# A change to a kernel

A Trainium2 kernel in raw Bass. Each change is traced through the code before it is run; then its result is given, and at the end why.

## The inputs

From the reference program:

~~~python
D_MODEL = 2048
BATCH = 1
SEQ = 256
DEPTH = 1
A_HEADS = 16
A_HEAD_DIM = 128
A_PATTERNS = ((128, 1), (512, 4), (2048, 16))
A_BLOCK = 128
A_WIDTH = A_HEADS * A_HEAD_DIM
B_HEADS = 16
Q_LORA = 512
KV_LORA = 512
QK_NOPE = 128
QK_ROPE = 64
V_HEAD = 128
ROPE_THETA = 10000.0
Q_BLOCK = 128
N_KEYS = 128
N_EXPERTS = N_KEYS * N_KEYS
PEER_HEADS = 8
PEER_QDIM = 256
PEER_TOPK = 16
PEER_CHUNK = 128
LN_EPS = 1e-5
RMS_EPS = 1e-6
ALPHA = (2.0 * DEPTH) ** 0.25
BETA = (8.0 * DEPTH) ** -0.25
NEG = -1e30
IN_SIZES = (A_WIDTH, A_WIDTH, A_WIDTH, Q_LORA, KV_LORA, QK_ROPE, 2 * D_MODEL)
IN_WIDTH = sum(IN_SIZES)
IN_SPLITS = tuple(int(v) for v in np.cumsum(IN_SIZES)[:-1])
kernel_name = 'hybrid_dilated_mla_peer_deepnorm'
~~~

The reference program's inputs, by name, type and shape:

~~~text
x: float32 [1, 256, 2048]
w_in: float32 [1, 2048, 11328]
b_gates: float32 [1, 4096]
a_w_out: float32 [1, 2048, 2048]
mla_q_norm: float32 [1, 512]
mla_w_uq: float32 [1, 512, 3072]
mla_kv_norm: float32 [1, 512]
mla_w_ukv: float32 [1, 512, 4096]
mla_w_out: float32 [1, 2048, 2048]
w_out: float32 [1, 2048, 2048]
ln1_g: float32 [1, 2048]
ln1_b: float32 [1, 2048]
peer_w_query: float32 [1, 2048, 2048]
peer_sub_keys_1: float32 [1, 128, 128]
peer_sub_keys_2: float32 [1, 128, 128]
peer_expert_down: float32 [1, 16384, 2048]
peer_expert_up: float32 [1, 16384, 2048]
ln2_g: float32 [1, 2048]
ln2_b: float32 [1, 2048]
~~~

## The kernel

This version passes the check below. Parts that the changes do not touch are left out, as marked.

~~~python
import math
from contextlib import ExitStack
import numpy as np
import concourse.bass as bass
from concourse import mybir
F32 = mybir.dt.float32
F32R = mybir.dt.float32r
U32 = mybir.dt.uint32
ALU = mybir.AluOpType
ACT = mybir.ActivationFunctionType
AX_X = mybir.AxisListType.X
P = 128
T = 256
TT = T // P
D = 2048
KD = D // P
HEADS = 16
LORA = 512
KL = LORA // P
ROPE = 64
NOPE = 128
NKEYS = 128
PEER_HEADS = 8
TOPK = 16
# ... lines 25 to 38 left out
T_WQ = T_WO + KD
T_DN = T_WQ + KD
T_UP = T_DN + NKEYS
N_TILES = T_UP + NKEYS
HALF = 1024
WIDE = 384
UNITS = PEER_HEADS * TT
BLANKS = NKEYS // 4
ROUTED = 16
DENSE = T - ROUTED
ROUTED_AT = P - ROUTED
GROUPS = P // ROUTED
COLUMNS = SLOTS // GROUPS
# ... lines 52 to 63 stand in the diff
C_ONE = C_ID + P
C_IOTA = C_ONE + P
C_SLOPE = C_IOTA + TOPK
C_TOKEN = C_SLOPE + HEADS
N_CONST = C_TOKEN + 16
S_BG, S_QN, S_KN, S_G1, S_B1 = 0, 2 * KD, 2 * KD + KL, 2 * KD + 2 * KL, 3 * KD + 2 * KL
N_SMALL = 4 * KD + 2 * KL + 8
class Tile:
    def __init__(self, const, i=0, step=0):
        self.const, self.i, self.step = const, i, step
        self.par = const % 2
        self.n = i * step + const if step else const
        self.pair = i * (step // 2) + const // 2 if step else const // 2
    def next(self):
        return Tile(self.const + 1, self.i, self.step)
    def half(self, hf):
        return self.n * 2 + hf
    def slot(self, hf):
        return 2 * self.par + hf
class Chain:
    def __init__(self, eng, sem):
        self.eng, self.sem, self.base, self.k = eng, sem, 0, 0
    def link(self, ins):
        ins.then_inc(self.sem, 1)
        self.k += 1
        self.eng.wait_ge(self.sem, self.base + self.k)
# ... lines 90 to 96 left out
def build(nc, stream, x_t, const_in, small_in, keys_t, ln2, rows_dram, y_out, a_dram, g_dram):
    ctx = ExitStack()
    def sb(name, shape, dt=F32, stack=ctx):
        return stack.enter_context(nc.sbuf_tensor(name, shape, dt))
    def sem(name):
        return ctx.enter_context(nc.semaphore(name))
    raw = sb("raw", [P, 4, HALF])
    w_first = sb("w_first", [P, 2, 2, HALF], F32R)
    sb("gap_w", [P, 32])
    w_second = sb("w_second", [P, 2, 2, HALF], F32R)
    w_hi = [(w_first, w_second)[s % 2][:, 0, s // 2, :] for s in range(4)]
    w_lo = [(w_first, w_second)[s % 2][:, 1, s // 2, :] for s in range(4)]
    small = sb("small", [P, N_SMALL])
# ... lines 110 to 117 stand in the diff
    mix_mem = ExitStack()
    b_hi = sb("b_hi", [P, KD, T], F32R, mix_mem)
    b_lo = sb("b_lo", [P, KD, T], F32R, mix_mem)
    gate_a = sb("gate_a", [P, KD, T], F32, mix_mem)
    gate_b = sb("gate_b", [P, KD, T], F32, mix_mem)
    lat = sb("lat", [P, 2 * KL, T], F32, mix_mem)
# ... lines 124 to 138 left out
    down_mem = ExitStack()
    qp = sb("qp", [P, KD, T], F32, down_mem)
    keys = sb("keys", [P, 2, NKEYS], F32, down_mem)
# ... lines 142 to 149 left out
    sc = sb("sc", [P, TT, 2 * PEER_HEADS, NKEYS], F32, down_mem)
    act4 = sb("act4", [P, 2, 4, T], F32, down_mem)
    work = sb("work", [P, TOPK * TOPK], F32, down_mem)
    cand = sb("cand", [P, TOPK * TOPK], F32, down_mem)
    pick = sb("pick", [P, 2, TOPK, TOPK], F32, down_mem)
    val = sb("val", [P, 3, TOPK], F32, down_mem)
    idx = sb("idx", [P, 3, TOPK], U32, down_mem)
    idx2 = sb("idx2", [P, 2, TOPK], U32, down_mem)
    idx_f = sb("idx_f", [P, 4, TOPK], F32, down_mem)
    slot = sb("slot", [P, 2, TOPK], F32, down_mem)
# ... lines 160 to 165 stand in the diff
    up_mem = ExitStack()
    a_in = sb("a_in", [P, 2, 4, T], F32, up_mem)
    g_in = sb("g_in", [P, 2, 4, T], F32, up_mem)
    m_f = sb("m_f", [P, 2, T], F32, up_mem)
    m_hi = sb("m_hi", [P, 2, T], F32R, up_mem)
    m_lo = sb("m_lo", [P, 2, T], F32R, up_mem)
# ... lines 172 to 179 left out
    ps = ctx.enter_context(nc.psum_tensor("ps", [P, 8 * 512], F32))
    acc = [ps[:, 0:1024], ps[:, 1024:2048]]
# ... lines 182 to 186 left out
    raw_in = [sem(f"raw_in{s}") for s in range(4)]
    hi_ready, lo_ready, half_used = sem("hi_ready"), sem("lo_ready"), sem("half_used")
    acc_free = [sem("acc_free0"), sem("acc_free1")]
    x_in, par_in, keys_in, ln2_in = [sem(f"x_in{q}") for q in range(4)], sem("par_in"), sem("keys_in"), sem("ln2_in")
    par_in2 = sem("par_in2")
    x_hi, x_lo, vt_ready, vt_mm, v_ready = sem("x_hi"), sem("x_lo"), sem("vt_ready"), sem("vt_mm"), sem("v_ready")
    eps_ok, sum_ready, u_ready = sem("eps_ok"), sem("sum_ready"), sem("u_ready")
    ev_q, ev_v = sem("ev_q"), sem("ev_v")
    s_ready, max_ready, p_ready, pn_ready = sem("s_ready"), sem("max_ready"), sem("p_ready"), sem("pn_ready")
    pt_ready, pts_ready, o_ready, o_hi, o_lo = sem("pt_ready"), sem("pts_ready"), sem("o_ready"), sem("o_hi"), sem("o_lo")
    sq_ready, ms_ready, var_ready, std_ready = sem("sq_ready"), sem("ms_ready"), sem("var_ready"), sem("std_ready")
    cn_ready, c_hi_r, c_lo_r, kr_ready, rope_q = sem("cn_ready"), sem("c_hi_r"), sem("c_lo_r"), sem("kr_ready"), sem("rope_q")
    mix_f, mix_hi, mix_lo = sem("mix_f"), sem("mix_hi"), sem("mix_lo")
    r_hi_r, r_lo_r, cols_hi, cols_lo = sem("r_hi_r"), sem("r_lo_r"), sem("cols_hi"), sem("cols_lo")
    csum_ready, gain_ready, q_ready, q_scaled, q_done = (
        sem("csum_ready"), sem("gain_ready"), sem("q_ready"), sem("q_scaled"), sem("q_done"))
    r_ready, mean_ready, cen_ready, csq_ready, cvar_ready = sem("r_ready"), sem("mean_ready"), sem("cen_ready"), sem("csq_ready"), sem("cvar_ready")
    h1_ready, h1_hi, h1_lo = sem("h1_ready"), sem("h1_hi"), sem("h1_lo")
    sc_mm, sc_ready, ht_mm, ht_ready = sem("sc_mm"), sem("sc_ready"), sem("ht_mm"), sem("ht_ready")
    a_out = [sem("a_out0"), sem("a_out1")]
    top_ready, gexp_ready, slots_ready = sem("top_ready"), sem("gexp_ready"), sem("slots_ready")
# ... lines 208 to 221 stand in the diff
    def list_col(k, h):
        return k % GROUPS, 2 * h + k // GROUPS
    r_sq = h1_n.rearrange("p t (q n) -> p (t q) n", q=2)
    q_s, k_s, qr_s = head[:, 0, :], head[:, 1, :], head[:, 3, :]
    v_s = head[:, 2, :].rearrange("p (b n) -> p b n", b=TT)
    g_view = g_dram.rearrange("(n j) p t -> n p j t", j=4)
# ... lines 228 to 243 left out
    def _(sp):
        def x_part(q):
            sp.dma_start(res[:, 4 * q:4 * q + 4, :], x_t[:, 4 * q:4 * q + 4, :]).then_inc(x_in[q], 16)
# ... lines 247 to 268 left out
    def _(pool):
        pool.wait_ge(x_in[3], 16)
        pool.dma_start(small[:], small_in).then_inc(par_in, 16)
# ... lines 272 to 282 left out
        for k in range(KD):
            pool.wait_ge(h1_lo, k + 1)
            ins = pool.tensor_scalar(res[:, k, :], res[:, k, :], small[:, S_B1 + k:S_B1 + k + 1], None, ALU.add)
            ins.then_inc(h1_ready, 1)
        pool.wait_ge(h1_lo, KD)
        pool.dma_start(ln2_s[:], ln2.partition_broadcast(P)).then_inc(ln2_in, 16)
        def loads(i, b):
            pool.dma_start(a_in[:, b], a_dram[i * 2 + b]).then_inc(ag_in[b], 16)
# ... lines 291 to 298 left out
        def scatter(tt, h, k):
            n = ROUTED_AT if tt else P
            j, c = list_col(k, h)
            pool.indirect_dma_start(out=g_cell, out_offset=bass.IndirectOffsetOnAxis(ap=lists[0:n, tt, 1, j, c:c + 1], axis=0),
                                    in_=lists[0:n, tt, 2, j, c:c + 1].bitcast(F32), in_offset=None,
                                    compute_op=ALU.add).then_inc(g_put[tt], 16)
# ... lines 305 to 309 left out
        def put_pair(c):
# ... lines 311 to 314 left out
            for c in (c, c + 1):
                pool.indirect_dma_start(out=g_cell, out_offset=bass.IndirectOffsetOnAxis(ap=routed[:, 1, c:c + 1], axis=0),
                                        in_=val_b[:, c:c + 1], in_offset=None, compute_op=ALU.add).then_inc(b_put, 16)
# ... lines 318 to 340 left out
        for b in range(2):
            pool.wait_ge(a_out[b], 32)
            loads(0, b)
        with pool.Fori(1, NKEYS // 8) as i:
            for b in range(2):
                pool.wait_ge(m_ready, i * 8 + (4 * b + 4))
                pool.wait_ge(a_out[b], i * 16 + 32)
                loads(i, b)
    @block.scalar
    def _(act):
        for b in range(2):
            act.sem_inc(acc_free[b], 1)
            act.sem_inc(a_out[b], 16)
        def hi(t, halves=(0, 1), moved=False):
            for hf in halves:
                act.wait_ge(raw_in[t.slot(hf)], t.pair * 16 + 16)
                act.wait_ge(half_used, t.half(hf) + 1)
                act.activation(weights(t, hf, moved)[0], raw[:, t.slot(hf), :], ACT.Copy).then_inc(hi_ready, 1)
        def done(t):
            act.wait_ge(half_used, t.half(1) + 1 + HALVES_FREE)
        def exps(a, with_sum):
# ... lines 362 to 365 left out
            act.activation(logit[:, 128:384], logit[:, 128:384], ACT.Exp, bias=stat[:, 1:2], **z).then_inc(p_ready, 1)
        def pt_copy(a):
            act.wait_ge(pt_ready, a + 1)
            act.activation(p_t[:], ps_p[:, 0:384], ACT.Copy).then_inc(pts_ready, 1)
        def out_hi(a, dst):
            act.wait_ge(o_ready, a + 1)
            act.activation(dst, ps_o[:, 0:T], ACT.Copy).then_inc(o_hi, 1)
        for q in range(4):
            act.wait_ge(x_in[q], 16)
            act.activation(a_hi[:, 4 * q:4 * q + 4, :], res[:, 4 * q:4 * q + 4, :], ACT.Copy).then_inc(x_hi, 1)
            if q in (0, 2):
                hi(Tile(0), (q // 2,))
        def v_copy(a):
            act.wait_ge(vt_mm, a + 1)
            act.activation(v_s, ps_m[:, 0:T].rearrange("p (b n) -> p b n", b=TT), ACT.Copy).then_inc(v_ready, 1)
        def head_a(h, first):
# ... lines 382 to 384 left out
            act.activation(q_s, acc[t.par][:, 0:T], ACT.Copy).then_inc(acc_free[t.par], 1)
# ... lines 386 to 390 left out
            act.activation(k_s, acc[t.par][:, 0:T], ACT.Copy).then_inc(acc_free[t.par], 1)
# ... lines 392 to 396 left out
            act.activation(v_t[:], acc[t.par][:, 0:T], ACT.Copy).then_inc(acc_free[t.par], 1)
# ... lines 398 to 403 left out
            act.activation(gate_a[:, h, :], acc[t.par][:, 0:T], ACT.Identity, bias=small[:, one(h)]).then_inc(acc_free[t.par], 1)
# ... lines 405 to 408 left out
        def squares(c):
            t = Tile(T_LAT + KL * c + KL - 1)
            act.wait_ge(acc_free[t.par], t.pair + 2)
# ... lines 412 to 416 left out
        def norm_hi(c):
            act.wait_ge(cn_ready, c + 1)
            act.activation(c_hi[:, KL * c:KL * c + KL, :], lat[:, KL * c:KL * c + KL, :], ACT.Copy).then_inc(c_hi_r, 1)
        for m in range(2 * KL):
            t = Tile(T_LAT + m)
            hi(t.next())
# ... lines 423 to 427 left out
            act.activation(lat[:, m, :], acc[t.par][:, 0:T], ACT.Copy).then_inc(acc_free[t.par], 1)
# ... lines 429 to 432 left out
        hi(Tile(T_LAT + 2 * KL + 1))
        norm_hi(0)
        hi(Tile(T_LAT + 2 * KL + 2))
        norm_root(1)
        def gates(i, b, first):
            t = Tile(T_GB + b, i, 2) if not first else Tile(T_GB + 2 * i + b)
            if not first or i or b:
                hi(t.next())
# ... lines 441 to 444 left out
            act.activation(gate_b[:, one(i * 2 + b), :], acc[t.par][:, 0:T].rearrange("p (o t) -> p o t", o=1), ACT.Sigmoid,
                           bias=small[:, one(i * 2 + (KD + b))]).then_inc(acc_free[t.par], 1)
# ... lines 447 to 452 left out
        def head_b(h, first, a):
            t = Tile(T_MLA, h, 2) if not first else Tile(T_MLA)
            hi(t.next())
# ... lines 456 to 458 left out
            A = acc[t.par]
            act.activation(q_s, A[:, 0:T], ACT.Copy).then_inc(ev_q, 1)
            act.activation(k_s, A[:, 512:512 + T], ACT.Copy)
            act.activation(v_t[:], A[:, 768:1024], ACT.Copy).then_inc(ev_v, 1)
            t = t.next()
            hi(t.next())
            if not first:
                out_hi(a - 1, a_hi[:, h - 1, :])
# ... lines 467 to 471 left out
        def mix(i, b, first):
            t = Tile(T_MO + b, i, 2) if not first else Tile(T_MO + b)
            hi(t.next())
            if first and b == 0:
                pt_copy(2 * HEADS - 1)
                out_hi(2 * HEADS - 1, a_hi[:, HEADS - 1, :])
            act.wait_ge(mix_f, i * 2 + (b + 1))
            act.activation(b_hi[:, i * 2 + b, :], lat[:, b, :], ACT.Copy).then_inc(mix_hi, 1)
# ... lines 480 to 486 left out
        act.activation(r_hi[:, :, T:T + 1], small[:, S_G1:S_G1 + KD].rearrange("p (k o) -> p k o", o=1), ACT.Copy)
        act.activation(r_hi[:, :, T + 1:T + 2], small[:, S_B1:S_B1 + KD].rearrange("p (k o) -> p k o", o=1), ACT.Copy).then_inc(cols_hi, 1)
        with act.Fori(0, KD // 2) as i:
            for b in range(2):
                t = Tile(T_WO + b, i, 2)
                hi(t.next())
                act.wait_ge(acc_free[t.par], t.pair + 2)
                act.activation(r_hi[:, one(i * 2 + b), 0:T], res[:, one(i * 2 + b), :], ACT.Copy,
                               scale=small[:, one(i * 2 + (S_G1 + b))]).then_inc(r_hi_r, 1)
        def square(q):
            act.wait_ge(cen_ready, q + 1)
            act.activation(r_sq[:, q, :].rearrange("p (a t) -> p a t", a=4), res[:, 4 * q:4 * q + 4, :], ACT.Square).then_inc(csq_ready, 1)
        def gains(b):
            t = Tile(T_WQ + b)
            done(t)
# ... lines 502 to 508 stand in the diff
        for b in range(KD):
            hi(Tile(T_WQ + b).next())
            if b == 0:
                square(0)
                square(1)
# ... lines 514 to 523 left out
        for k in h1_part(KD - 1):
            h1_high(k)
        for b in (KD - 1, KD):
            for j in q_part(b):
                q_shift(j)
        for g in range(8):
# ... lines 530 to 570 stand in the diff
                if last and b == 7:
                    break
                hi(t.next(), moved=not first or b > 0)
                n = i * 8 + b if not last else NKEYS - 8 + b
                m_high(n + 1, (b + 1) % 2)
        up_tiles(0, False, True)
        with act.Fori(1, NKEYS // 8 - 1) as i:
# ... lines 578 to 581 left out
        for tt in range(TT):
            act.wait_ge(nmean_ready, tt + 1)
            for c in range(4):
                act.activation(junk[:, c, :], y_s[:, tt, 512 * c:512 * c + 512], ACT.Square, bias=moment[:, tt, 0:1],
                               accum_out=squares_s[:, tt, c:c + 1]).then_inc(act_step, 1)
            act.wait_ge(act_step, 5 * tt + 4)
            act.activation(junk[:, 0, 0:4], squares_s[:, tt, :], ACT.Identity, accum_out=moment[:, tt, 1:2]).then_inc(act_step, 1)
            act.wait_ge(act_step, 5 * tt + 5)
            act.activation(moment[:, tt, 2:3], moment[:, tt, 1:2], ACT.Sqrt, bias=stat[:, 14:15], scale=1.0 / D).then_inc(sd_ready, 1)
    @block.vector
    def _(dve):
        ch = Chain(dve, dve_step)
        link = ch.link
        dve.sem_inc(lo_ready, HALVES_FREE)
        dve.sem_inc(o_lo, 1)
        dve.sem_inc(m_ready, 8)
        def lo(t, halves=(0, 1), moved=False):
            for hf in halves:
                s = t.slot(hf)
                dve.wait_ge(hi_ready, t.half(hf) + 1)
                high, low = weights(t, hf, moved)
                dve.tensor_tensor(low, raw[:, s, :], high.bitcast(F32), ALU.subtract).then_inc(lo_ready, 1)
        def done(t):
            dve.wait_ge(half_used, t.half(1) + 1 + HALVES_FREE)
        def softmax(a, dilated, h):
            dve.wait_ge(s_ready, a + 1)
            if dilated:
                link(dve.scalar_tensor_tensor(out=logit[:], in0=col(C_D, 384), scalar=cst[:, bass.ds(h + C_SLOPE, 1)],
                                              in1=col(C_NA, 384), op0=ALU.mult, op1=ALU.add))
                link(dve.scalar_tensor_tensor(out=logit[:], in0=ps_s[:, 0:384], scalar=SCALE_A, in1=logit[:],
                                              op0=ALU.mult, op1=ALU.add))
            else:
                link(dve.scalar_tensor_tensor(out=logit[:], in0=ps_s[:, 0:384], scalar=SCALE_B, in1=col(C_NB, 384),
                                              op0=ALU.mult, op1=ALU.add))
# ... lines 616 to 626 left out
        def out_lo(a, dst, hi_part):
            dve.wait_ge(o_hi, a + 1)
            dve.tensor_tensor(dst, ps_o[:, 0:T], hi_part, ALU.subtract).then_inc(o_lo, 1)
        dve.memset(stat[:, 14:15], LN_EPS).then_inc(eps_ok, 1)
        for q in range(4):
            dve.wait_ge(x_hi, q + 1)
            dve.tensor_tensor(a_lo[:, 4 * q:4 * q + 4, :], res[:, 4 * q:4 * q + 4, :], a_hi[:, 4 * q:4 * q + 4, :].bitcast(F32),
                              ALU.subtract).then_inc(x_lo, 1)
            if q in (0, 2):
                lo(Tile(0), (q // 2,))
        def head_a(h, first):
            t = Tile(T_QKVG, h, 4) if not first else Tile(0)
            lo(t.next())
            t = t.next()
            lo(t.next())
            t = t.next()
            lo(t.next())
# ... lines 644 to 646 left out
            lo(t.next())
# ... lines 648 to 656 left out
        def rotary(t, src, dst, signal, copied=None):
# ... lines 658 to 663 left out
            dve.tensor_tensor(rot[:, 1, :], src[ROPE:P], col(C_ROPE, T)[ROPE:P], ALU.mult).then_inc(acc_free[t.par], 1)
            dve.wait_ge(acc_free[t.par], t.pair + 2)
            dve.tensor_tensor(dst, rot[:, 0, :], rot[:, 1, :], ALU.add).then_inc(signal, 1)
        def norm_var(c):
            dve.wait_ge(ms_ready, c + 1)
            dve.tensor_scalar(rstd[c][:], (ps_m, ps_s)[c][:, 0:T], 1.0 / LORA, RMS_EPS, ALU.mult, ALU.add).then_inc(var_ready, 1)
# ... lines 670 to 678 left out
        def norm_lo(c):
            dve.wait_ge(c_hi_r, c + 1)
            s = slice(KL * c, KL * c + KL)
            dve.tensor_tensor(c_lo[:, s, :], lat[:, s, :], c_hi[:, s, :].bitcast(F32), ALU.subtract).then_inc(c_lo_r, 1)
# ... lines 683 to 697 left out
        rotary(t, acc[t.par][:, 0:T], kr_s[0:ROPE, :], kr_ready)
        lo(Tile(T_GB + 2))
        norm_inverse(1)
        lo(Tile(T_GB + 3))
        norm_apply(1)
        lo(Tile(T_GB + 4))
        norm_lo(1)
        with dve.Fori(2, KD // 2) as i:
            for b in range(2):
                lo(Tile(T_GB + b, i, 2).next())
        def head_b(h, first, a):
            t = Tile(T_MLA, h, 2) if not first else Tile(T_MLA)
            lo(t.next())
            rotary(t, acc[t.par][:, T:2 * T], qr_s[0:ROPE, :], rope_q, a - (HEADS - 1))
            t = t.next()
            lo(t.next())
            done(t)
            dve.tensor_tensor(gate_a[:, h, :], acc[t.par][:, 0:T], gate_a[:, h, :], ALU.mult).then_inc(acc_free[t.par], 1)
            if not first:
                out_lo(a - 1, a_lo[:, h - 1, :], a_hi[:, h - 1, :].bitcast(F32))
# ... lines 718 to 723 left out
        def mix(i, b, first):
            t = Tile(T_MO + b, i, 2) if not first else Tile(T_MO + b)
            lo(t.next())
            if first and b == 0:
                out_lo(2 * HEADS - 1, a_lo[:, HEADS - 1, :], a_hi[:, HEADS - 1, :].bitcast(F32))
            done(t)
            dve.tensor_tensor(gate_b[:, i * 2 + b, :], acc[t.par][:, 0:T], gate_b[:, i * 2 + b, :],
                              ALU.mult).then_inc(acc_free[t.par], 1)
            dve.wait_ge(acc_free[t.par], t.pair + 2)
            dve.tensor_tensor(lat[:, b, :], gate_b[:, i * 2 + b, :], gate_a[:, i * 2 + b, :], ALU.add).then_inc(mix_f, 1)
            dve.wait_ge(mix_hi, i * 2 + (b + 1))
            dve.tensor_tensor(b_lo[:, i * 2 + b, :], lat[:, b, :], b_hi[:, i * 2 + b, :].bitcast(F32),
                              ALU.subtract).then_inc(mix_lo, 1)
# ... lines 737 to 743 left out
        for c, at in enumerate((S_G1, S_B1)):
            ins = dve.tensor_tensor(r_lo[:, :, T + c:T + c + 1], small[:, at:at + KD].rearrange("p (k o) -> p k o", o=1),
                                    r_hi[:, :, T + c:T + c + 1].bitcast(F32), ALU.subtract)
        ins.then_inc(cols_lo, 1)
        with dve.Fori(0, KD // 2) as i:
            for b in range(2):
                t = Tile(T_WO + b, i, 2)
                lo(t.next())
                done(t)
                dve.scalar_tensor_tensor(out=res[:, i * 2 + b, :], in0=res[:, i * 2 + b, :], scalar=ALPHA, in1=acc[t.par][:, 0:T],
                                         op0=ALU.mult, op1=ALU.add).then_inc(acc_free[t.par], 1)
                dve.wait_ge(acc_free[t.par], t.pair + 2)
                dve.tensor_tensor(run[:, b, :], run[:, b, :], res[:, i * 2 + b, :], ALU.add).then_inc(sum_ready, 1)
                dve.wait_ge(r_hi_r, i * 2 + (b + 1))
                dve.scalar_tensor_tensor(out=r_lo[:, one(i * 2 + b), 0:T], in0=res[:, one(i * 2 + b), :],
                                         scalar=small[:, one(i * 2 + (S_G1 + b))], in1=r_hi[:, one(i * 2 + b), 0:T].bitcast(F32),
                                         op0=ALU.mult, op1=ALU.subtract).then_inc(r_lo_r, 1)
        def center(q):
            s = slice(4 * q, 4 * q + 4)
            dve.tensor_tensor(res[:, s, :], res[:, s, :], n_mean[:].rearrange("p (a t) -> p a t", a=1).to_broadcast([P, 4, T]),
                              ALU.add).then_inc(cen_ready, 1)
        def add_squares(q):
            dve.wait_ge(csq_ready, q + 1)
            link(dve.tensor_tensor(r_sq[:, 0, :], r_sq[:, 0, :], r_sq[:, q, :], ALU.add))
        def less_mean(b):
            t = Tile(T_WQ + b)
            dve.wait_ge(gain_ready, b + 1)
            dve.scalar_tensor_tensor(out=qp[:, b, :], in0=n_mean[:], scalar=gain[:, b, 0:1], in1=acc[t.par][:, 0:T],
                                     op0=ALU.mult, op1=ALU.add).then_inc(q_ready, 1)
            dve.sem_inc(acc_free[t.par], 1)
        def q_scale(j):
            dve.wait_ge(q_ready, j + 1)
            dve.tensor_tensor(qp[:, j, :], qp[:, j, :], n_rstd[:], ALU.mult).then_inc(q_scaled, 1)
        def h1_scale(k):
            dve.scalar_tensor_tensor(out=res[:, k, :], in0=res[:, k, :], scalar=small[:, S_G1 + k:S_G1 + k + 1],
                                     in1=n_rstd[:], op0=ALU.mult, op1=ALU.mult).then_inc(u_ready, 1)
# ... lines 780 to 787 stand in the diff
                dve.wait_ge(mean_ready, 1)
                link(dve.tensor_scalar(n_mean[:], ps_m[:, 0:T], -1.0 / D, None, ALU.mult))
                center(0)
                center(1)
            if b in (1, 2):
# ... lines 793 to 797 left out
            if b == 4:
                add_squares(3)
                dve.sem_inc(csum_ready, 1)
            if b == 6:
                dve.wait_ge(mean_ready, 2)
                dve.tensor_scalar(n_rstd[:], ps_s[:, 0:T], 1.0 / D, LN_EPS, ALU.mult, ALU.add).then_inc(cvar_ready, 1)
# ... lines 804 to 809 left out
                q_scale(j)
            less_mean(b)
            for k in h1_part(b - 1):
                h1_low(k)
        for j in q_part(KD):
# ... lines 815 to 821 stand in the diff
        def cols(v):
            return v.rearrange("p (o b) -> p o b", o=1).to_broadcast([P, TOPK, TOPK])
        def first8(lists):
            own_wait()
            for v, ix, src, rest in lists:
                ins = dve.max(out=v[:, 0:8], in_=src)
            link(ins)
            own_wait()
            for v, ix, src, rest in lists:
                dve.max_index(out=ix[:, 0:8], in_max=v[:, 0:8], in_values=src)
                ins = dve.match_replace(out=rest, in_to_replace=v[:, 0:8], in_values=src, imm_value=-3e38)
            link(ins)
        def next8(lists):
            own_wait()
            for v, ix, src, rest in lists:
                ins = dve.max(out=v[:, 8:16], in_=rest)
            link(ins)
        def next8_at(lists):
            own_wait()
            for v, ix, src, rest in lists:
                ins = dve.max_index(out=ix[:, 8:16], in_max=v[:, 8:16], in_values=rest)
            link(ins)
        def own_wait():
            dve.memset(carrier[:, 0:1], 0.0)
        both_halves = [(val[:, s, :], idx[:, s, :], cand[:, NKEYS * s:NKEYS * s + NKEYS], work[:, NKEYS * s:NKEYS * s + NKEYS])
                       for s in range(2)]
        pairs = [(val[:, 2, :], idx[:, 2, :], cand[:], work[:])]
        def key_lists(h, tt):
            link(dve.tensor_copy(cand[:].rearrange("p (s n) -> p s n", s=2), sc[:, tt, 2 * h:2 * h + 2, :]))
        def pair_list():
            link(dve.tensor_tensor(cand[:].rearrange("p (a b) -> p a b", b=TOPK), rows(val[:, 0, :]), cols(val[:, 1, :]), ALU.add))
        def top_score():
            dve.tensor_scalar(stat[:, 4:5], val[:, 2, 0:1], -1.0, None, ALU.mult).then_inc(top_ready, 1)
        four = [P, 2, TOPK, TOPK]
        def expert_picks():
            dve.tensor_scalar(idx2[:, 0, :], idx[:, 2, :], 4, None, ALU.logical_shift_right)
            link(dve.tensor_scalar(idx2[:, 1, :], idx[:, 2, :], 15, None, ALU.bitwise_and))
            dve.tensor_copy(idx_f[:, 0:2, :], idx[:, 0:2, :])
            link(dve.tensor_copy(idx_f[:, 2:4, :], idx2[:]))
            link(dve.tensor_tensor(pick[:], idx_f[:, 2:4, :].rearrange("p s (a o) -> p s a o", o=1).to_broadcast(four),
                                   iota[:, 0:TOPK].rearrange("p (s o b) -> p s o b", s=1, o=1).to_broadcast(four), ALU.is_equal))
        def by_group(v):
            return v.rearrange("p (f j) -> p f j", f=TOPK // GROUPS)
        def top_experts(u, h, tt):
            def to(n):
                return lists[:, tt, n, :, 2 * h:2 * h + 2].rearrange("p j f -> p f j")
            link(dve.tensor_tensor(pick[:], pick[:], idx_f[:, 0:2, :].rearrange("p s (o b) -> p s o b", o=1).to_broadcast(four),
                                   ALU.mult))
            link(dve.tensor_reduce(slot[:], pick[:], AX_X, ALU.add))
            if tt:
                dve.scalar_tensor_tensor(out=to(0), in0=by_group(slot[:, 0, :]), scalar=float(NKEYS), in1=by_group(slot[:, 1, :]),
                                         op0=ALU.mult, op1=ALU.add)
            link(dve.tensor_scalar(slot[:, 0, :], slot[:, 0, :], float(T), col(C_TOKEN + tt, 1), ALU.mult, ALU.add))
            dve.wait_ge(gexp_ready, u + 1)
            link(dve.reciprocal(stat[:, 15:16], stat[:, 5:6]))
            dve.scalar_tensor_tensor(out=to(1), in0=by_group(slot[:, 1, :]), scalar=float(T * NKEYS), in1=by_group(slot[:, 0, :]),
                                     op0=ALU.mult, op1=ALU.add)
            dve.tensor_scalar(to(2).bitcast(F32), by_group(val[:, 2, :]), stat[:, 15:16], None, ALU.mult).then_inc(slots_ready, 1)
            dve.wait_ge(slots_ready, u + 1)
        def dot(d):
            if d == 0:
                dve.wait_ge(rows_in, 16 * GROUPS)
            dve.wait_ge(row_in[d % ROW_BUFS], 16 * (d // ROW_BUFS) + 16)
            dve.scalar_tensor_tensor(out=row_buf[d % ROW_BUFS], in0=row_buf[d % ROW_BUFS], scalar=1.0, in1=h_rows[:], op0=ALU.mult, op1=ALU.mult,
                                     accum_out=u_b[:, d:d + 1]).then_inc(dot_ready, 1)
        def gated(half):
# ... lines 888 to 921 stand in the diff
                top_experts(u, h, tt)
            if n in DOT_TILES:
# ... lines 924 to 931 stand in the diff
                              ALU.mult).then_inc(m_ready, 1)
# ... lines 933 to 941 stand in the diff
                if last and b == 7:
                    break
                lo(t.next(), moved=not first or b > 0)
                n = i * 8 + b if not last else NKEYS - 8 + b
                dve.wait_ge(half_used, t.half(0) + HALVES_FREE)
                rnd = i if not last else NKEYS // 8 - 1
                m_mult(n + 1, (rnd + (1 if b < 7 else 2)) * 32, (b + 1) % 8)
                m_low(n + 1, (b + 1) % 2)
        up_tiles(0, False, True)
        with dve.Fori(1, NKEYS // 8 - 1) as i:
            up_tiles(i, False)
        up_tiles(0, True)
        def residual(tt, c):
            o = slice(512 * c, 512 * c + 512)
            dve.wait_ge(y_ready, 4 * tt + c + 1)
            return dve.scalar_tensor_tensor(out=y_s[:, tt, o], in0=h1_n[:, tt, o], scalar=ALPHA,
                                            in1=ps[:, D * tt + 512 * c:D * tt + 512 * c + 512], op0=ALU.mult, op1=ALU.add,
                                            accum_out=sums[:, tt, c:c + 1])
        def mean(tt, ins):
            link(ins)
            link(dve.tensor_reduce(moment[:, tt, 1:2], sums[:, tt, :], AX_X, ALU.add, negate=True))
            link(dve.tensor_scalar(moment[:, tt, 0:1], moment[:, tt, 1:2], 1.0 / D, None, ALU.mult))
            dve.sem_inc(nmean_ready, 1)
        def times_g(tt, c):
            o = slice(512 * c, 512 * c + 512)
            return dve.scalar_tensor_tensor(out=u_s[:, tt, o], in0=y_s[:, tt, o], scalar=moment[:, tt, 0:1], in1=ln2_s[:, 0, o],
                                            op0=ALU.add, op1=ALU.mult)
# ... lines 969 to 972 left out
        def plus_b(tt, c):
            o = slice(512 * c, 512 * c + 512)
            dve.scalar_tensor_tensor(out=u_s[:, tt, o], in0=u_s[:, tt, o], scalar=moment[:, tt, 3:4], in1=ln2_s[:, 1, o],
                                     op0=ALU.mult, op1=ALU.add).then_inc(out_ready, 1)
# ... lines 977 to 984 left out
        ins = times_g(0, 3)
# ... lines 986 to 998 left out
    def _(pe):
        pe.sem_inc(half_used, HALVES_FREE)
        def half_ready(t, hf):
            pe.wait_ge(lo_ready, t.half(hf) + 1 + HALVES_FREE)
        def three(out, w_slot, c0, cn, act_h, act_l, first, last):
            wh, wl = w_hi[w_slot][:, c0:c0 + cn], w_lo[w_slot][:, c0:c0 + cn]
            for q, (w, a) in enumerate(((wh, act_h), (wh, act_l), (wl, act_h))):
                ins = pe.matmul(out, w, a, start=first and q == 0, stop=last and q == 2)
            return ins
        def full(t, ah, al, before=None, n=T):
            pe.wait_ge(acc_free[t.par], t.pair + 1)
            for hf in range(2):
                half_ready(t, hf)
                for k in range(KD // 2):
                    kk = hf * (KD // 2) + k
                    if before is not None and kk in before:
                        before[kk]()
                    ins = three(acc[t.par][:, 0:n], t.slot(hf), P * k, P, ah[:, kk, 0:n], al[:, kk, 0:n], kk == 0, kk == KD - 1)
                ins.then_inc(half_used, 1)
        def up_proj(t):
            A = acc[t.par]
            pe.wait_ge(acc_free[t.par], t.pair + 1)
            half_ready(t, 0)
            for m in range(2):
                for k in range(KL):
                    ins = three(A[:, T * m:T * m + T], t.slot(0), LORA * m + P * k, P, c_hi[:, k, :], c_lo[:, k, :], k == 0, k == KL - 1)
            ins.then_inc(half_used, 1)
# ... lines 1026 to 1030 left out
            ins.then_inc(half_used, 1)
# ... lines 1032 to 1052 left out
        def quarters(sem):
            return {4 * q: lambda q=q: pe.wait_ge(sem, q + 1) for q in range(4)}
        def head_a(h, first):
# ... lines 1056 to 1066 left out
            pe.wait_ge(acc_free[0], u.pair + 2)
            pe.wait_ge(acc_free[1], u.pair + 2)
# ... lines 1069 to 1072 left out
            pe.wait_ge(acc_free[u.par], u.pair + 2)
# ... lines 1074 to 1084 left out
        for m in range(2 * KL + 1):
            full(Tile(T_LAT + m), a_hi, a_lo)
# ... lines 1087 to 1092 left out
        with pe.Fori(0, KD // 2) as i:
            for b in range(2):
                full(Tile(T_GB + b, i, 2), a_hi, a_lo)
# ... lines 1096 to 1099 left out
        def head_b(h, first, a):
# ... lines 1101 to 1105 left out
            full(t, b_hi, b_lo)
# ... lines 1107 to 1116 left out
        full(Tile(T_MO), a_hi, a_lo, {
# ... lines 1118 to 1120 left out
        full(Tile(T_MO + 1), a_hi, a_lo)
        with pe.Fori(1, KD // 2) as i:
            for b in range(2):
                full(Tile(T_MO + b, i, 2), a_hi, a_lo)
        pe.wait_ge(mix_lo, KD - 1)
        full(Tile(T_WO), b_hi, b_lo, {15: lambda: pe.wait_ge(mix_lo, KD)})
        full(Tile(T_WO + 1), b_hi, b_lo)
        with pe.Fori(1, KD // 2) as i:
            for b in range(2):
                full(Tile(T_WO + b, i, 2), b_hi, b_lo)
# ... lines 1131 to 1145 left out
        for b in range(KD):
            hooks = {k: lambda k=k: r_block(k) for k in range(KD)} if b == 0 else {8: square_sum} if b == 5 else None
            full(Tile(T_WQ + b), r_hi, r_lo, hooks, T + 2)
        pe.wait_ge(keys_in, 16)
        for g in range(8):
            tt, c0 = g % 2, 4 * (g // 2)
            pe.wait_ge(q_done, c0 + 4)
            if g >= 4:
                pe.wait_ge(sc_ready, g - 3)
# ... lines 1155 to 1157 left out
            ins.then_inc(sc_mm, 1)
        for g in range(8):
            tt, c0 = g % 2, 4 * (g // 2)
            pe.wait_ge(sc_ready, g + 5) if g < 4 else pe.wait_ge(ht_ready, g - 3)
            pe.wait_ge(h1_ready, c0 + 4)
            for c in range(4):
# ... lines 1164 to 1172 stand in the diff
            pe.wait_ge(mlo_ready, n + 1)
            for hf in range(2):
                half_ready(t, hf)
                high, low = weights(t, hf, moved)
                for tt in range(TT):
                    s = slice(P * tt, P * tt + P)
                    for q, (m, w) in enumerate(((m_hi, high), (m_hi, low), (m_lo, high))):
                        for c in range(2):
                            o = D * tt + HALF * hf + 512 * c
                            ins = pe.matmul(ps[:, o:o + 512], m[:, b % 2, s], w[:, 512 * c:512 * c + 512],
                                            start=first and q == 0, stop=False, skip_group_check=True)
                ins.then_inc(half_used, 1)
        def up_bank(t, b, tt, c):
# ... lines 1186 to 1188 left out
            high, low = weights(t, c // 2, True)
            pe.matmul(ps[:, o:o + 512], m_hi[:, b % 2, s], high[:, w], start=False, stop=False, skip_group_check=True)
            pe.matmul(ps[:, o:o + 512], m_hi[:, b % 2, s], low[:, w], start=False, stop=False, skip_group_check=True)
            return pe.matmul(ps[:, o:o + 512], m_lo[:, b % 2, s], high[:, w], start=False, stop=False, skip_group_check=True)
        for b in range(8):
            up(Tile(T_UP + b), b, b, b > 1, b == 0)
        with pe.Fori(1, NKEYS // 8 - 1) as i:
            for b in range(8):
                up(Tile(T_UP + b, i, 8), i * 8 + b, b)
        for b in range(6):
            up(Tile(T_UP + NKEYS - 8 + b), NKEYS - 8 + b, b)
        last = (Tile(N_TILES - 2), Tile(N_TILES - 1))
        for b, t in enumerate(last):
            pe.wait_ge(mlo_ready, NKEYS - 1 + b)
            for c in range(4):
                if c % 2 == 0:
                    half_ready(t, c // 2)
# ... lines 1206 to 1242 left out
def _stream(w_in, a_w_out, mla_w_uq, mla_w_ukv, mla_w_out, w_out, w_query, down, up):
# ... lines 1244 to 1254 left out
    dn = down.reshape(NKEYS, NKEYS, KD, P).transpose(1, 3, 2, 0).reshape(NKEYS, P, D)
# ... lines 1256 to 1278 left out
    args.append(nc.dram_tensor("a_dram", (NKEYS // 4, P, 4, T), F32).ap())
# ... lines 1280 to 1283 left out
~~~

## The check

Each version is built for the chip and then run in the instruction-level simulator with its race detector on. The run must end, and the outputs must be finite and agree with the reference within bounds. A version can fail by a data race, a semaphore race, a deadlock, NaN or inf, wrong values, a read of memory that it has not written, or a refusal by the build. The simulator fills memory that was never written with NaN and refuses most reads of bytes that still belong to an earlier tile.

## Change 1, to the kernel above

~~~diff
--- before.py
+++ after.py
@@ -52,12 +52,12 @@
 ROW_BUFS = 4
 FIRST_UNITS = [(1, h) for h in range(5)]
 LATER_UNITS = [(1, 5), (0, 0), (1, 6), (0, 1), (1, 7)] + [(0, h) for h in range(2, 8)]
-FETCH_AT = [34, 45, 56, 63, 71, 78, 85, 89, 93, 96, 101, 105]
-PAIR_AT = [112, 120, 128, 136, 144, 152, 160, 168]
-DOT_TILES = [46, 51, 56, 61, 66, 71] + list(range(75, 95, 2))
-GELU_TILES = [79, 87, 95]
+FETCH_AT = [48, 64, 77, 86, 96, 104, 109, 112, 117, 121, 124, 128]
+PAIR_AT = [134, 139, 144, 149, 155, 160, 165, 170]
+DOT_TILES = [52, 58, 64, 70, 76, 82] + list(range(85, 105, 2))
+GELU_TILES = [89, 97, 105]
 GELU_COLS = [slice(0, 8), slice(8, 12), slice(12, 16)]
-UNIT_AT = [4 * u if u < 8 else 32 + 5 * (u - 8) for u in range(UNITS)] + [72]
+UNIT_AT = [0] + [5 * u - 4 if u < 8 else 36 + 6 * (u - 8) for u in range(1, UNITS)] + [84]
 C_D, C_NA, C_NB, C_C = 0, 384, 768, 1152
 C_ROPE = 1536
 C_ID = C_ROPE + T
@@ -110,8 +110,8 @@
     stat = sb("stat", [P, 16])
     carrier = sb("carrier", [P, 16])
     sb("gap_a", [P, 96])
-    a_hi = sb("a_hi", [P, KD, T], F32R)
-    a_lo = sb("a_lo", [P, KD, T], F32R)
+    a_all = sb("a_all", [P, KD, 2 * T], F32R)
+    a_hi, a_lo = a_all[:, :, 0:T], a_all[:, :, T:2 * T]
     res = sb("res", [P, KD, T])
     cst = sb("cst", [P, N_CONST])
     sb("gap_b", [P, 80])
@@ -160,6 +160,7 @@
     lists = sb("lists", [P, TT, 3, GROUPS, COLUMNS], U32, down_mem)
     routed = sb("routed", [P, 3, COLUMNS], U32, down_mem)
     h_rows = sb("h_rows", [P, D], F32, down_mem)
+    part = sb("part", [P, 2, DENSE], F32, down_mem)
     u_b = sb("u_b", [P, COLUMNS], F32, down_mem)
     val_b = sb("val_b", [P, COLUMNS], F32, down_mem)
     down_mem.close()
@@ -208,14 +209,16 @@
     blank_ready, g_zero, g_put = sem("blank_ready"), sem("g_zero"), [sem("g_put0"), sem("g_put1")]
     pad_ready = sem("pad_ready")
     ones_ready, rows_in, routed_in, row_in = sem("ones_ready"), sem("rows_in"), sem("routed_in"), [sem(f"row_in{b}") for b in range(ROW_BUFS)]
+    part_ready, gelu_done = sem("part_ready"), sem("gelu_done")
     dot_ready, ub_gelu, vb_ready, b_put = sem("dot_ready"), sem("ub_gelu"), sem("vb_ready"), sem("b_put")
     ag_in = [sem("ag_in0"), sem("ag_in1")]
     m_ready, mhi_ready, mlo_ready, y_ready = sem("m_ready"), sem("mhi_ready"), sem("mlo_ready"), sem("y_ready")
     nmean_ready, sd_ready, out_ready, y_done = (
         sem("nmean_ready"), sem("sd_ready"), sem("out_ready"), sem("y_done"))
     dve_step, act_step = sem("dve_step"), sem("act_step")
-    up_hi = a_hi.rearrange("p k t -> p (k t)")[:, 16:16 + 2 * HALF].rearrange("p (s n) -> p s n", s=2)
-    up_lo = a_lo.rearrange("p k t -> p (k t)")[:, 16:16 + 2 * HALF].rearrange("p (s n) -> p s n", s=2)
+    a_flat = a_all.rearrange("p k t -> p (k t)")
+    up_hi = a_flat[:, 16:16 + 2 * HALF].rearrange("p (s n) -> p s n", s=2)
+    up_lo = a_flat[:, KD * T + 16:KD * T + 16 + 2 * HALF].rearrange("p (s n) -> p s n", s=2)
     def weights(t, hf, moved=False):
         return (up_hi[:, t.par, :], up_lo[:, t.par, :]) if moved and hf else (w_hi[t.slot(hf)], w_lo[t.slot(hf)])
     row_buf = [m.rearrange("p k t -> p (k t)")[:, D * b:D * b + D] for m in (qp, res) for b in range(2)]
@@ -502,7 +505,8 @@
             act.activation(gain[:, b, :], acc[t.par][:, T:T + 2], ACT.Copy).then_inc(gain_ready, 1)
         def h1_high(k):
             act.wait_ge(u_ready, k + 1)
-            act.activation(a_hi[:, k, :], res[:, k, :], ACT.Identity, bias=small[:, S_B1 + k:S_B1 + k + 1]).then_inc(h1_hi, 1)
+            act.activation(a_all[:, k, 0:DENSE], res[:, k, 0:DENSE], ACT.Identity,
+                           bias=small[:, S_B1 + k:S_B1 + k + 1]).then_inc(h1_hi, 1)
         def q_shift(j):
             act.wait_ge(q_scaled, j + 1)
             act.activation(qp[:, j, :], qp[:, j, :], ACT.Identity, bias=gain[:, j, 1:2]).then_inc(q_done, 1)
@@ -530,41 +534,48 @@
             act.wait_ge(sc_mm, g + 1)
             act.activation(sc[:, g % 2, 4 * (g // 2):4 * (g // 2) + 4, :], spare[g % 4].rearrange("p (a n) -> p a n", a=4),
                            ACT.Copy).then_inc(sc_ready, 1)
+        hi(Tile(T_DN + 1))
         for g in range(8):
             act.wait_ge(ht_mm, g + 1)
             act.activation(h1_n[:, g % 2, 512 * (g // 2):512 * (g // 2) + 512], spare[g % 4], ACT.Copy).then_inc(ht_ready, 1)
         def m_high(n, par):
             act.wait_ge(m_ready, n + 1 + 8)
             act.activation(m_hi[:, par, :], m_f[:, par, :], ACT.Copy).then_inc(mhi_ready, 1)
-        def gelu(t, b, rnd):
+        def copy_low(n):
+            t = Tile(T_DN + n)
             done(t)
-            if b % 4 == 0:
-                act.wait_ge(a_out[b // 4], rnd * 16 + 16)
-            act.activation(act4[:, b // 4, b % 4, 0:DENSE], acc[t.par][:, 0:DENSE], ACT.Gelu).then_inc(acc_free[t.par], 1)
-            if b % 4 == 3:
-                act.wait_ge(acc_free[t.par], t.pair + 2)
-                act.dma_start(a_dram[rnd * 2 + b // 4], act4[:, b // 4, :, :]).then_inc(a_out[b // 4], 16)
+            act.activation(part[:, t.par, :], acc[t.par][:, DENSE:2 * DENSE], ACT.Copy).then_inc(part_ready, 1)
+        def gelu(n):
+            b = n // 4 % 2
+            t = Tile(T_DN + n)
+            act.wait_ge(acc_free[t.par], t.pair + 2)
+            if n % 4 == 0:
+                act.wait_ge(a_out[b], n // 8 * 16 + 16)
+            act.activation(act4[:, b, n % 4, 0:DENSE], part[:, t.par, :], ACT.Gelu).then_inc(gelu_done, 1)
+            if n % 4 == 3:
+                act.wait_ge(gelu_done, n + 1)
+                act.dma_start(a_dram[n // 4], act4[:, b, :, :]).then_inc(a_out[b], 16)
         def top_exp(u):
             act.wait_ge(top_ready, u + 1)
             act.activation(val[:, 2, :], val[:, 2, :], ACT.Exp, bias=stat[:, 4:5], accum_out=stat[:, 5:6]).then_inc(gexp_ready, 1)
         act.wait_ge(ones_ready, 1)
-        for n in range(NKEYS - 8):
+        top_exp(0)
+        for n in range(NKEYS):
             t = Tile(T_DN + n)
-            hi(t.next())
-            if n + 1 in UNIT_AT[1:]:
+            if n:
+                hi(t.next())
+                gelu(n - 1)
+            if n + 1 in UNIT_AT[2:]:
                 top_exp(UNIT_AT.index(n + 1) - 1)
             if n in GELU_TILES:
                 half = GELU_TILES.index(n)
                 c = GELU_COLS[half]
                 act.wait_ge(dot_ready, c.stop)
                 act.activation(val_b[:, c], u_b[:, c], ACT.Gelu).then_inc(ub_gelu, 1)
-            gelu(t, n % 8, n // 8)
-        for b in range(8):
-            t = Tile(T_DN + NKEYS - 8 + b)
-            hi(t.next())
-            if b == 7:
+            if n == NKEYS - 1:
                 m_high(0, 0)
-            gelu(t, b, NKEYS // 8 - 1)
+            copy_low(n)
+        gelu(NKEYS - 1)
         def up_tiles(i, last, first=False):
             for b in range(8):
                 t = Tile(T_UP + b, i, 8) if not last else Tile(T_UP + NKEYS - 8 + b)
@@ -780,8 +791,8 @@
         def h1_low(k):
             dve.wait_ge(u_ready, k + 1)
             dve.wait_ge(h1_hi, k + 1)
-            dve.scalar_tensor_tensor(out=a_lo[:, k, :], in0=res[:, k, :], scalar=small[:, S_B1 + k:S_B1 + k + 1],
-                                     in1=a_hi[:, k, :].bitcast(F32), op0=ALU.add, op1=ALU.subtract).then_inc(h1_lo, 1)
+            dve.scalar_tensor_tensor(out=a_all[:, k, DENSE:2 * DENSE], in0=res[:, k, 0:DENSE], scalar=small[:, S_B1 + k:S_B1 + k + 1],
+                                     in1=a_all[:, k, 0:DENSE].bitcast(F32), op0=ALU.add, op1=ALU.subtract).then_inc(h1_lo, 1)
         for b in range(KD):
             lo(Tile(T_WQ + b).next())
             if b == 0:
@@ -815,7 +826,7 @@
             q_scale(j)
         for k in h1_part(KD - 1):
             h1_low(k)
-        dve.wait_ge(sc_ready, 8)
+        dve.wait_ge(sc_ready, 2)
         dve.memset(act4[:, :, :, DENSE:T], 1.0).then_inc(ones_ready, 1)
         def rows(v):
             return v.rearrange("p (a o) -> p a o", o=1).to_broadcast([P, TOPK, TOPK])
@@ -888,34 +899,52 @@
             c = GELU_COLS[half]
             dve.wait_ge(ub_gelu, half + 1)
             dve.tensor_tensor(val_b[:, c], val_b[:, c], routed[:, 2, c].bitcast(F32), ALU.mult).then_inc(vb_ready, 1)
-        for n in range(NKEYS - 8):
+        def add_low(n):
+            t = Tile(T_DN + n)
+            dve.wait_ge(part_ready, n + 1)
+            dve.tensor_tensor(part[:, t.par, :], acc[t.par][:, 0:DENSE], part[:, t.par, :], ALU.add).then_inc(acc_free[t.par], 1)
+        key_lists(0, 1)
+        first8(both_halves)
+        next8(both_halves)
+        next8_at(both_halves)
+        pair_list()
+        first8(pairs)
+        lo(Tile(T_DN + 1))
+        next8(pairs)
+        next8_at(pairs)
+        top_score()
+        expert_picks()
+        dve.wait_ge(sc_ready, 8)
+        top_experts(0, 0, 1)
+        for n in range(1, NKEYS - 1):
+            add_low(n - 1)
             lo(Tile(T_DN + n).next())
-            u = next((u for u in range(UNITS) if n < UNIT_AT[u + 1]), UNITS)
+            u = next((u for u in range(1, UNITS) if n < UNIT_AT[u + 1]), UNITS)
             h, tt = u % PEER_HEADS, 1 - u // PEER_HEADS
             at = n - UNIT_AT[u]
             tiles = UNIT_AT[u + 1] - UNIT_AT[u] if u < UNITS else 0
             if tiles and at == 0:
                 key_lists(h, tt)
                 first8(both_halves)
-                if tiles == 4:
-                    next8(both_halves)
             elif tiles and at == 1:
+                next8(both_halves)
+                next8_at(both_halves)
                 if tiles == 5:
-                    next8(both_halves)
-                next8_at(both_halves)
-                pair_list()
-                if tiles == 4:
-                    first8(pairs)
+                    pair_list()
             elif tiles and at == 2:
+                if tiles == 6:
+                    pair_list()
+                first8(pairs)
                 if tiles == 5:
-                    first8(pairs)
+                    next8(pairs)
+            elif tiles == 6 and at == 3:
                 next8(pairs)
-                if tiles == 4:
-                    next8_at(pairs)
-                    top_score()
-                    expert_picks()
+                next8_at(pairs)
             elif tiles == 5 and at == 3:
                 next8_at(pairs)
+                top_score()
+                expert_picks()
+            elif tiles == 6 and at == 4:
                 top_score()
                 expert_picks()
             elif tiles and at == tiles - 1:
@@ -924,8 +953,6 @@
                 dot(DOT_TILES.index(n))
             if n - 1 in GELU_TILES:
                 gated(GELU_TILES.index(n - 1))
-        for b in range(7):
-            lo(Tile(T_DN + NKEYS - 8 + b).next())
         def m_mult(n, blk, b):
             dve.wait_ge(ag_in[(b // 4) % 2], blk)
             dve.tensor_tensor(m_f[:, b % 2, :], a_in[:, (b // 4) % 2, b % 4, :], g_in[:, (b // 4) % 2, b % 4, :],
@@ -933,9 +960,11 @@
         def m_low(n, par):
             dve.wait_ge(mhi_ready, n + 1)
             dve.tensor_tensor(m_lo[:, par, :], m_f[:, par, :], m_hi[:, par, :].bitcast(F32), ALU.subtract).then_inc(mlo_ready, 1)
+        add_low(NKEYS - 2)
         lo(Tile(T_UP))
         m_mult(0, 32, 0)
         m_low(0, 0)
+        add_low(NKEYS - 1)
         def up_tiles(i, last, first=False):
             for b in range(8):
                 t = Tile(T_UP + b, i, 8) if not last else Tile(T_UP + NKEYS - 8 + b)
@@ -1164,9 +1193,24 @@
                 ins = pe.transpose(spare[g % 4][:, P * c:P * c + P], res[:, c0 + c, P * tt:P * tt + P], ident)
             ins.then_inc(ht_mm, 1)
         pe.wait_ge(h1_lo, KD)
+        def down(t):
+            pe.wait_ge(acc_free[t.par], t.pair + 1)
+            both, high = acc[t.par][:, 0:2 * DENSE], acc[t.par][:, 0:DENSE]
+            for hf in range(2):
+                half_ready(t, hf)
+                for k in range(KD // 2):
+                    kk = hf * (KD // 2) + k
+                    wh, wl = w_hi[t.slot(hf)][:, P * k:P * k + P], w_lo[t.slot(hf)][:, P * k:P * k + P]
+                    if kk < KD - 1:
+                        pe.matmul(both, wh, a_all[:, kk, 0:2 * DENSE], start=kk == 0, stop=False)
+                        ins = pe.matmul(high, wl, a_all[:, kk, 0:DENSE], start=False, stop=False)
+                    else:
+                        pe.matmul(high, wl, a_all[:, kk, 0:DENSE], start=False, stop=False)
+                        ins = pe.matmul(both, wh, a_all[:, kk, 0:2 * DENSE], start=False, stop=True)
+                ins.then_inc(half_used, 1)
         with pe.Fori(0, NKEYS // 8) as i:
             for b in range(8):
-                full(Tile(T_DN + b, i, 8), a_hi, a_lo, n=DENSE)
+                down(Tile(T_DN + b, i, 8))
         for t in (Tile(T_UP - 2), Tile(T_UP - 1)):
             pe.wait_ge(acc_free[t.par], t.pair + 2)
         def up(t, n, b, moved=True, first=False):
~~~

### Trace

1. Hunks in order.
- Schedule constants retimed. `UNIT_AT` becomes 0, 1, 6, 11, 16, 21, 26, 31, 36, 42, …, 78, 84.
- `a_hi`/`a_lo` become interleaved views of `a_all` [P, 16, 512], same bytes.
- New `part` [P, 2, 240] F32 in `down_mem`.
- New semaphores `part_ready`, `gelu_done`.
- `up_hi` is flat 16..2064 of `a_all`, `up_lo` flat 4112..6160.
- `h1_high` writes `a_all[:, k, 0:240]`.
- ACT: `hi(Tile(T_DN + 1))` hoisted, `copy_low` added, `gelu` reads `part`, `top_exp(0)` precedes the loop.
- `h1_low` writes `a_all[:, k, 240:480]`.
- `sc_ready` wait drops from 8 to 2.
- DVE: `add_low`, unit 0 hoisted, loop `range(1, 127)`, units of 5 or 6 tiles.
- Tail `lo` loop removed.
- `add_low(126)`, `add_low(127)` around the first `m_mult`.
- PE: `down` replaces `full`, banks 0 and 2.

2. Arithmetic of `down`. Does the product survive? `both` is 480 fp32, inside one bank. At kk=0 `start=True` writes columns 0:480, so `high` accumulates on 0:240. Columns 0:240 hold wh·hi + wl·hi, columns 240:480 hold wh·lo. `copy_low` moves 240:480 to `part`, `add_low` adds 0:240. These are the three terms of `three`. Operands read, `a_all[:, kk, 0:480]`, are written by `h1_high` and `h1_low`, behind `pe.wait_ge(h1_lo, KD)`. The last matmul is `both` with `stop=True`. How the builder treats a narrower output inside the group is not printed.

3. Weight halves. ACT issues `hi` for DN+1 early, DN+2..DN+128 at n=1..127. DVE issues `lo` for DN+1 early, DN+2..DN+127 at n=1..126, then `lo(Tile(T_UP))`, which is DN+128. Can the early `hi` block the `ht_ready` copies? It needs `half_used >= half + 1`; the increments come from tile WQ+15 given the initial `HALVES_FREE`, whose value is not printed, and this is the same one-tile lookahead as every `hi(t.next())`. WQ+15 precedes the transposes on PE, so no cycle forms.

4. Bank sharing on `acc[par]`. `copy_low(n)` starts with `done(t)`, so PE has finished tile n. `add_low(n)` has `dve.wait_ge(part_ready, n + 1)`, so the ACT read is complete before the DVE read of that bank. PE tile n+2 waits `acc_free >= pair + 1`, raised by `add_low(n)`. One increment per tile: n=0..125 in the loop, 126 and 127 after. The PE wait `pair + 2` before `up` is met by those two. `add_low` has one PSUM input, which is legal.

5. Reuse of `part`. ACT order at trip n: `hi`, `gelu(n-1)`, `copy_low(n)`. `gelu(n)` waits `acc_free >= pair + 2`, which is `add_low(n)`. `copy_low(n+2)` overwrites the slot that `gelu(n)` read one trip earlier on the same engine, with `copy_low(n+1)`, two `hi` copies and `gelu(n+1)` between. For n=3, 7, …, 127 `act.wait_ge(gelu_done, n + 1)` orders it directly. For the others, `done(n+2)` gives no chain: it follows PE tile n+2, which follows `add_low(n)`, not `gelu(n)`. This is a same-engine write after read; ScalarE's queue is strict FIFO, and the Trainium skill does not say that such a pair needs a semaphore. It stays a residual risk.

6. `act4` and `a_out`. `gelu(0)` waits `a_out[0] >= 16`, `gelu(8)` 32, `gelu(124)` `a_out[1] >= 256`. Each DMA waits `gelu_done >= n + 1`. The counts equal the old ones, and `a_dram[n // 4]` equals `rnd*2 + b//4`.

7. Unit 0 and exponent timing. `key_lists(0, 1)` reads `sc[:, 1, 0:2]`, written by copy g=1, covered by `sc_ready >= 2`. `top_exp(0)` follows the eight `ht` copies; these need PE transposes, which wait on `sc_ready`, `ht_ready`, `h1_ready`, all raised without anything later on DVE. Unit 1: DVE `top_score` at n=4; ACT `top_exp(1)` at n=5 since 6 is `UNIT_AT[2]`; DVE `top_experts` at n=5 follows `add_low(4)`, which ACT's `gelu(4)` needs. Unit 8: score at n=40, both at n=41. Unit 15: score at 82, both at 83. No cycle appears.

8. The index u at the end. For n≥84, u=16, `UNIT_AT[16]`=84 exists, `tiles`=0. `h, tt = u % 8, 1 - u // 8` is an unchanged line. Dots: index 7 at n=87, `ub_gelu` at 89; index 11 at 95, at 97; index 15 at 103, at 105. The pool code using `FETCH_AT`/`PAIR_AT` is left out.

9. The lowered wait. The memset of `act4` and the writes to `cand`, `work`, `val`, `idx` now run after 2 of 8 score copies. Those tensors alias earlier-phase memory; lines 124 to 138 and 142 to 149, which place `r_hi`, `gain`, `h1_n`, are left out. `sc_ready >= 2` implies PE finished every WQ tile, since score matmuls follow them in order. `dve.wait_ge(sc_ready, 8)` is restored before `top_experts(0, 0, 1)` and all later `key_lists`.

10. Moved `up_hi`/`up_lo`. First moved write on ACT: `hi(t.next(), moved=not first or b > 0)` at b=1, after `copy_low(127)` with `done`. `lo` follows through `hi_ready`. The regions 16..2064 and 4112..6160 are disjoint, and PE has finished with `a_all`.

11. Aliasing of `part` with `up_mem`. `m_mult(0)` and `m_low(0)` write `m_f`, `m_lo` while `part` is live for 127; pool loads fill `a_in`/`g_in` from `a_out >= 32`. Per partition `up_mem` prints 8192 + 8192 + 3×2048 = 22528 bytes. `qp` (16384), `keys` (1024) and the start of `sc` precede `part`, which lies past 16384 + 1024 + 16384 + 8192 + `h_rows` 8192. The printed early buffers miss it. `u_s`, `y_s`, `junk` are written after `up`. Growth is 1920 bytes; the total cannot be formed.

12. Tail order. ACT n=127: `hi(T_UP)`, `gelu(126)` needs `add_low(126)`, which DVE issues first after the loop and needs `copy_low(126)` from trip 126. `m_high(0)` needs `m_mult(0)`, which follows `lo(T_UP)` and waits on `ag_in[0]` from pool. `copy_low(127)` then frees `add_low(127)`, placed after `m_low(0)`. `gelu(127)` issues the last `a_dram` store. The chain is acyclic.

13. Layout in the early phase. `a_hi[:, 4q:4q+4, :]` is now strided by 512; each matmul operand `ah[:, kk, 0:n]` stays contiguous. `h1_high(k)` writes 0:240 and `h1_low` 240:480, over old attention output whose last reader, the T_MO tiles, precedes `u_ready`.

14. Weighing. No printed line gives a certain fault. The riskiest new access is the pair of ACT and DVE reads of one `acc` bank, closed by `dve.wait_ge(part_ready, n + 1)`. Remaining risks, all possible rather than certain: the same-engine reuse of `part`, the lowered `sc_ready` wait over unprinted aliases, SBUF space, the mixed-width group. The forecast is a pass.

Verdict before the run: it passes the check (chance of passing: 66 in 100).

### Result

The version passed the check. It also gave the right result on a Trainium2 chip.

## Why change 1 passed

A near version failed with a data race:

~~~text
PsumBankConflict: PSUM bank conflict (core 0): PE WRITE(ps) and the earlier DVE READ(ps) both use PSUM bank 0, partitions 0-31, and nothing orders them: the earlier instruction is DVE instruction #1877 and engine PE is only synchronized with DVE instructions through #1876.
Prior Instruction I-6523 : DVE TensorTensor wait:S[part_ready]>=128 out=[dt.float32@part_set:[[480, 128], [1, 240]]] in=[dt.float32@ps_set:[[4096, 128], [1, 240]], dt.float32@part_set:[[480, 128], [1, 240]]] op=AluOpType.add  update:S[sum_done]++1
[cut]
~~~

From that version to this one:

~~~diff
--- before.py
+++ after.py
@@ -210,5 +210,5 @@
     pad_ready = sem("pad_ready")
     ones_ready, rows_in, routed_in, row_in = sem("ones_ready"), sem("rows_in"), sem("routed_in"), [sem(f"row_in{b}") for b in range(ROW_BUFS)]
-    part_ready, sum_done, gelu_done = sem("part_ready"), sem("sum_done"), sem("gelu_done")
+    part_ready, gelu_done = sem("part_ready"), sem("gelu_done")
     dot_ready, ub_gelu, vb_ready, b_put = sem("dot_ready"), sem("ub_gelu"), sem("vb_ready"), sem("b_put")
     ag_in = [sem("ag_in0"), sem("ag_in1")]
@@ -548,8 +548,9 @@
         def gelu(n):
             b = n // 4 % 2
-            act.wait_ge(sum_done, n + 1)
+            t = Tile(T_DN + n)
+            act.wait_ge(acc_free[t.par], t.pair + 2)
             if n % 4 == 0:
                 act.wait_ge(a_out[b], n // 8 * 16 + 16)
-            act.activation(act4[:, b, n % 4, 0:DENSE], part[:, Tile(T_DN + n).par, :], ACT.Gelu).then_inc(gelu_done, 1)
+            act.activation(act4[:, b, n % 4, 0:DENSE], part[:, t.par, :], ACT.Gelu).then_inc(gelu_done, 1)
             if n % 4 == 3:
                 act.wait_ge(gelu_done, n + 1)
@@ -902,6 +903,5 @@
             t = Tile(T_DN + n)
             dve.wait_ge(part_ready, n + 1)
-            dve.tensor_tensor(part[:, t.par, :], acc[t.par][:, 0:DENSE], part[:, t.par, :], ALU.add).then_inc(sum_done, 1)
-            dve.sem_inc(acc_free[t.par], 1)
+            dve.tensor_tensor(part[:, t.par, :], acc[t.par][:, 0:DENSE], part[:, t.par, :], ALU.add).then_inc(acc_free[t.par], 1)
         key_lists(0, 1)
         first8(both_halves)
~~~

The change gives each down tile's accumulator two readers on two engines: `copy_low` on ScalarE reads `acc[t.par][:, DENSE:2 * DENSE]`, then `add_low` on VectorE reads `acc[t.par][:, 0:DENSE]`. `dve.wait_ge(part_ready, n + 1)` puts the VectorE read behind the ScalarE read. The VectorE read is therefore the last one, and TensorE may rewrite the bank only after it completes. The passing line attaches the release to the read itself: `.then_inc(acc_free[t.par], 1)`.

The near version put `sum_done` on that instruction and raised `acc_free` by a separate `dve.sem_inc(acc_free[t.par], 1)`. The message names this read: I-6523 waits `part_ready>=128`, which is `add_low(127)`, and updates `sum_done`. It says PE is synchronized only through DVE #1876, while the read is #1877. The PE write is cut from the message; it is likely a matmul of `up`, after `pe.wait_ge(acc_free[t.par], t.pair + 2)`.

The rule comes from the Trainium skill, "PSUM — Partial Sum Buffer": a sequencer-only instruction waits for earlier work to be dispatched, not completed, so the increment belongs on the engine instruction; a PE write with a VectorE read of one bank and quadrant collides. `less_mean` keeps a trailing `sem_inc`; what covers it is not run apart, and no message names it.

The trace in hindsight. Step 4 decided it: it ordered the two reads by `part_ready` and traced PE's wait to the increment "raised by `add_low(n)`", without noting that the attachment of that increment is what makes it a completion signal.

Step 1 says "banks 0 and 2"; that rested on `T_DN`'s parity not mattering, and it stands. Step 5 has the order on ScalarE right, but it counts too few ordered cases. For n=2, 6, …, 122 the `gelu_done` wait inside `gelu(n+1)` comes before `copy_low(n+2)` and covers `gelu(n)` as well, and n=127 has no later `copy_low`; only n=0, 1, 4, 5, … lack a `gelu_done` wait before the slot is written again.

Steps 3, 8, 9 and 11 rested on left-out lines. The run settles SBUF space, the mixed-width group, the lowered `sc_ready` wait and the reuse of `part`; the chip result agreed.

To carry over. When a change makes a new instruction the last reader of a PSUM bank, check that the semaphore TensorE waits on is incremented by that instruction's own `then_inc`, or that something else covers the read; a following `sem_inc` alone does not. Check also that the two engines reading the bank are ordered with each other.
